# A change to a kernel

A Trainium2 kernel in Tile. Each change is traced through the code before it is run; then its result is given, and at the end why.

## The inputs

From the reference program:

~~~python
D_MODEL = 2048
BATCH = 1
SEQ = 512
DEPTH = 1
RMS_EPS = 1e-6
PLE_DIM = 256
SSD_HEAD_DIM = 64
SSD_INNER = D_MODEL
SSD_HEADS = SSD_INNER // SSD_HEAD_DIM
SSD_GROUPS = 4
SSD_STATE = 128
SSD_BC = SSD_GROUPS * SSD_STATE
SSD_CHUNK = 256
CONV_K = 4
CONV_CH = SSD_INNER + 2 * SSD_BC
POOL_WINDOWS = (2, 4, 8, 16)
POOL_WIDTH = D_MODEL
POOL_GROUPS = len(POOL_WINDOWS)
POOL_GROUP_W = POOL_WIDTH // POOL_GROUPS
ATTN_PATTERNS = ((128, 1), (512, 4), (2048, 16))
ATTN_HEAD_DIM = 128
ATTN_HEADS_PER_GROUP = 4
ATTN_HEADS = ATTN_HEADS_PER_GROUP * len(ATTN_PATTERNS)
ATTN_QKV_W = ATTN_HEADS * ATTN_HEAD_DIM
ATTN_OUT = ATTN_HEADS_PER_GROUP * ATTN_HEAD_DIM
ATTN_BLOCK = 128
N_BRANCHES = 3
IN_SIZES = (SSD_INNER, CONV_CH, SSD_HEADS,
            POOL_WIDTH, POOL_WIDTH,
            ATTN_QKV_W, ATTN_QKV_W, ATTN_QKV_W,
            ATTN_OUT,
            N_BRANCHES * D_MODEL)
N_IN = sum(IN_SIZES)
IN_SPLITS = tuple(int(s) for s in np.cumsum(IN_SIZES)[:-1])
~~~

The reference program's inputs, by name, type and shape:

~~~text
x: float32 [1, 512, 2048]
p: float32 [1, 1, 512, 256]
norm_g: float32 [1, 2048]
w_in: float32 [1, 2048, 20512]
conv_w: float32 [1, 4, 3072]
conv_b: float32 [1, 3072]
dt_bias: float32 [1, 32]
a_log: float32 [1, 32]
d_skip: float32 [1, 32]
ssd_norm_g: float32 [1, 2048]
w_br_ssd: float32 [1, 2048, 2048]
pool_w: float32 [1, 4, 512, 512]
pool_scale: float32 [1, 2048]
w_br_pool: float32 [1, 2048, 2048]
q_norm_g: float32 [1, 128]
k_norm_g: float32 [1, 128]
w_br_attn: float32 [1, 512, 2048]
w_out: float32 [1, 2048, 2048]
ple_norm_g: float32 [1, 2048]
w_ple_gate: float32 [1, 2048, 2048]
w_ple_proj: float32 [1, 256, 2048]
~~~

## The kernel

This version passes the check below.

~~~python
from collections import deque
from contextlib import ExitStack
import concourse.bass as bass
import concourse.tile as tile
from concourse import mybir
from concourse.masks import make_identity
from concourse._compat import with_exitstack
F32 = mybir.dt.float32
F32R = mybir.dt.float32r
AF = mybir.ActivationFunctionType
ALU = mybir.AluOpType
AX = mybir.AxisListType
PSUM = bass.MemoryType.PSUM
DRAM = bass.MemoryType.DRAM
L = 512
D = 2048
NT = 54
EPS = 1e-6
NEG = -3e38
SCALE = 128.0 ** -0.5
Z_SSD, XBC, BM, CM, DT = 0, 2048, 4096, 4608, 5120
U_POOL, Z_POOL, QO, KO, VO, Z_ATT, GATES = 5152, 7200, 9248, 10784, 12320, 13856, 14368
WINDOWS = (2, 4, 8, 16)
DIL = (1, 4, 4)
@with_exitstack
def hybrid_kernel(ctx: ExitStack, tc: tile.TileContext, x, p, norm_g, w_in, conv_w, conv_b, dt_bias, a_log,
                  d_skip, ssd_norm_g, w_br_ssd, pool_w, pool_scale, w_br_pool, q_norm_g, k_norm_g, w_br_attn,
                  w_out, ple_norm_g, w_ple_gate, w_ple_proj, out):
    nc = tc.nc
    V, A, G, PE = nc.vector, nc.scalar, nc.gpsimd, nc.tensor
    x, out = x[0], out[0]
    p, w_in, conv_w = p[0, 0], w_in[0], conv_w[0]
    w_br_ssd, pool_w, w_br_pool, w_br_attn = w_br_ssd[0], pool_w[0], w_br_pool[0], w_br_attn[0]
    w_out, w_ple_gate, w_ple_proj = w_out[0], w_ple_gate[0], w_ple_proj[0]
    const = ctx.enter_context(tc.tile_pool(name="const", bufs=1))
    big = ctx.enter_context(tc.tile_pool(name="big", bufs=2))
    tp = ctx.enter_context(tc.tile_pool(name="tp", bufs=NT))
    wp = ctx.enter_context(tc.tile_pool(name="wp", bufs=3))
    psum = ctx.enter_context(tc.tile_pool(name="psum", bufs=3, space=PSUM))
    dram = ctx.enter_context(tc.tile_pool(name="dram", bufs=1, space=DRAM))
    ctx.enter_context(tc.manual_schedule())
    def T(name="t", dtype=F32):
        return tp.tile([128, L], dtype, name=name, tag="t")
    def PS():
        return psum.tile([128, L], F32, name="ps", tag="s", bufs=3)
    def PG():
        return psum.tile([128, L], F32, name="pg", tag="g", bufs=5)
    def rows(t):
        return slice(t * 128, (t + 1) * 128)
    tasks, other = deque(), deque()
    now = {"t": 0}
    def step(q):
        while q:
            try:
                next(q[0])
                return
            except StopIteration:
                q.popleft()
    def tick():
        now["t"] += 1
        step(tasks)
        step(other)
    def flush():
        while tasks or other:
            tick()
    def fresh(t0, n):
        while now["t"] < t0 + n:
            yield
    plan, raws, parts = [], {}, {}
    state = {"dma": 0, "split": 0}
    EARLY = 6
    def load(n):
        while state["dma"] <= n and state["dma"] < len(plan):
            src, k, c = plan[state["dma"]]
            t = wp.tile([128, k, c], F32, name="raw", tag="raw", bufs=2)
            nc.sync.dma_start(out=t, in_=src.rearrange("(k p) c -> p k c", p=128))
            raws[state["dma"]] = t
            state["dma"] += 1
    def split(n):
        while state["split"] <= n and state["split"] < len(plan):
            i = state["split"]
            load(i)
            r = raws.pop(i)
            _, k, c = plan[i]
            if c == 32:
                hl = wp.tile([128, k, 2 * c], F32R, name="hi", tag="hi")
                A.copy(hl[:, :, 0:c], r)
                V.tensor_sub(hl[:, :, c:], r, hl[:, :, 0:c].bitcast(F32))
                parts[i] = hl
            else:
                hi = wp.tile([128, k, c], F32R, name="hi", tag="hi")
                lo = wp.tile([128, k, c], F32R, name="lo", tag="lo")
                A.copy(hi, r)
                (G if 1 < i < EARLY else V).tensor_tensor(lo, r, hi.bitcast(F32), op=ALU.subtract)
                parts[i] = (hi, lo)
            state["split"] += 1
            load(i + 2)
    jobs = []
    def product(ps, lh, ll, rh, rl, first, last):
        PE.matmul(ps, lhsT=lh, rhs=rh, start=first, stop=False)
        PE.matmul(ps, lhsT=lh, rhs=rl, start=False, stop=False)
        PE.matmul(ps, lhsT=ll, rhs=rh, start=False, stop=last)
    def job_a(w, c0, kn, xk, evac, pre=None, post=None):
        es = []
        for e in range(kn // 2):
            plan.append((w[e * 256:(e + 1) * 256, c0:c0 + L], 2, L))
            es.append(len(plan) - 1)
        def run():
            ps = {}
            for e, idx in enumerate(es):
                split(idx + (1 if idx < 4 else 2))
                hi, lo = parts.pop(idx)
                for t in range(4):
                    if e == 0:
                        ps[t] = PG()
                    for k in range(2):
                        kt = 2 * e + k
                        xh, xl = xk(kt, t)
                        product(ps[t], xh, xl, hi[:, k], lo[:, k], kt == 0, kt == kn - 1)
                if e == len(es) - 1:
                    for t in range(4):
                        evac(t, ps[t])
                    if post:
                        post()
                tick()
        jobs.append((pre, run))
    def job_b(w, c0, kn, xk, evac, pre=None, post=None, tiles=2):
        es = []
        for e in range(kn // 4):
            plan.append((w[e * 512:(e + 1) * 512, c0:c0 + tiles * 128], 4, tiles * 128))
            es.append(len(plan) - 1)
        def run():
            ps = {}
            for e, idx in enumerate(es):
                split(idx + 2)
                hi, lo = parts.pop(idx)
                for n in range(tiles):
                    if e == 0:
                        ps[n] = PG()
                    for k in range(4):
                        kt = 4 * e + k
                        xh, xl = xk(kt)
                        product(ps[n], hi[:, k, rows(n)], lo[:, k, rows(n)], xh, xl, kt == 0, kt == kn - 1)
                if e == len(es) - 1:
                    for n in range(tiles):
                        evac(n, ps[n])
                    if post:
                        post()
                tick()
        jobs.append((pre, run))
    def hook(f):
        jobs.append((f, lambda: None))
    ident = const.tile([128, 128], F32, name="ident")
    make_identity(nc, ident)
    cols = const.tile([128, 188], F32, name="cols")
    SG, PSC, PLG, CB, QK, CW, DSK = 0, 16, 32, 48, 72, 76, 172
    small = const.tile([128, 160], F32, name="small")
    small_at = {"n": 0}
    def sm(n):
        a = small_at["n"]
        small_at["n"] += n
        assert small_at["n"] <= 160
        return small[:, a:a + n]
    ss16, rt16 = sm(16), sm(16)
    ss16b, rt16b = sm(16), sm(16)
    scr16, scr16b = sm(16), sm(16)
    def rsqrt(dst, src, tmp, inv_n):
        V.tensor_scalar(src, src, inv_n, EPS, op0=ALU.mult, op1=ALU.add)
        A.activation(tmp, src, AF.Sqrt)
        V.reciprocal(dst, tmp)
        V.tensor_mul(tmp, dst, dst)
        V.tensor_mul(tmp, tmp, src)
        V.tensor_scalar(tmp, tmp, -0.5, 1.5, op0=ALU.mult, op1=ALU.add)
        V.tensor_mul(dst, dst, tmp)
    def split_to(hi, lo, src):
        A.copy(hi, src)
        V.tensor_sub(lo, src, hi.bitcast(F32))
    def split_scaled(hi, lo, ps, col):
        A.activation(hi, ps, AF.Identity, scale=col)
        V.scalar_tensor_tensor(lo, ps, col, hi.bitcast(F32), op0=ALU.mult, op1=ALU.subtract)
    def row_bcast(ap1, n, off=0):
        return bass.AP(tensor=ap1.tensor, offset=ap1.offset + off, ap=[[0, 128], [1, n]])
    ple_d = dram.tile([L, D], F32, name="ple_d")
    pT = {}
    def load_p():
        pt = []
        for i in range(2):
            t = T("p")
            nc.sync.dma_start(out=t.rearrange("q (t c) -> q t c", t=2),
                              in_=p[i * 256:(i + 1) * 256, :].rearrange("(t q) c -> q t c", q=128))
            pt.append(t)
        return pt
    xt = [[T("x") for _ in range(4)] for _ in range(4)]
    def load_xt(t):
        for j in range(4):
            nc.sync.dma_start(out=xt[t][j], in_=x[rows(t), j * L:(j + 1) * L])
    def load_columns():
        va, vb = T("va"), T("vb")
        V.memset(va[0:80, 0:128], 0.0)
        for o, ap, n in ((SG, ssd_norm_g, 16), (PSC, pool_scale, 16), (PLG, ple_norm_g, 16), (CB, conv_b, 24),
                         (QK, q_norm_g, 1), (QK + 1, k_norm_g, 1)):
            G.dma_start(out=va[o:o + n, 0:128], in_=ap[0].rearrange("(r c) -> r c", c=128))
        G.dma_start(out=vb[0:96, 0:128], in_=conv_w.rearrange("k (r c) -> (k r) c", c=128))
        for i in range(2):
            G.dma_start(out=cols[64 * i:64 * i + 64, DSK:DSK + 16],
                        in_=bass.AP(tensor=d_skip.tensor, offset=d_skip.offset + i, ap=[[0, 64], [2, 16]]))
        yield
        yield
        ps = PS()
        PE.transpose(ps[:, 0:76], va[0:76, 0:128], ident[0:76, 0:76])
        PE.transpose(ps[:, 128:224], vb[0:96, 0:128], ident[0:96, 0:96])
        V.tensor_copy(cols[:, 0:76], ps[:, 0:76])
        V.tensor_copy(cols[:, CW:CW + 96], ps[:, 128:224])
        V.tensor_mul(cols[:, QK + 2:QK + 3], cols[:, QK:QK + 1], cols[:, QK + 1:QK + 2])
    def col(o):
        return cols[:, o:o + 1]
    Hh = big.tile([128, 16, L], F32R, name="hh", tag="H")
    Hl = big.tile([128, 16, L], F32R, name="hl", tag="H")
    HT = [Hh, Hl]
    gb = []
    def warm(n):
        ps = PG()
        for _ in range(n):
            PE.matmul(ps[:, 0:128], lhsT=ident, rhs=ident, start=True, stop=True)
    def start():
        grow = T("grow")
        nc.sync.dma_start(out=grow[0:4], in_=norm_g.rearrange("o (r c) -> (o r) c", c=L))
        pt = load_p()
        load(0)
        load_xt(0)
        load(1)
        load_xt(1)
        load_xt(2)
        A.activation(scr16[:, 0:1], ident[:, 0:1], AF.Sqrt)
        def g_rows(j):
            ps = PG()
            PE.matmul(ps, lhsT=ident[0:4, j:j + 1].to_broadcast([4, 128]), rhs=grow[0:4], start=True, stop=True)
            gb.append(T("gb"))
            A.copy(gb[j], ps)
        warm(4)
        for kt in range(2):
            ps = PS()
            for t in range(4):
                c = (t % 2) * 256 + kt * 128
                PE.transpose(ps[:, rows(t)], pt[t // 2][:, c:c + 128], ident)
            pT[kt] = T("ph", F32R), T("pl", F32R)
            split_to(*pT[kt], ps)
        split(0)
        g_rows(0)
        g_rows(1)
        for j in range(2, 4):
            gb.append(T("gb"))
            G.dma_start(out=gb[j], in_=row_bcast(norm_g, L, j * L))
        load_xt(3)
    def x_sq(t):
        for j in range(4):
            sq = T("sq")
            A.activation(sq, xt[t][j], AF.Square, accum_out=ss16[:, 4 * t + j:4 * t + j + 1])
    def x_scale(t):
        V.tensor_reduce(rt16b[:, t:t + 1], ss16[:, 4 * t:4 * t + 4], axis=AX.X, op=ALU.add)
        rsqrt(rt16[:, t:t + 1], rt16b[:, t:t + 1], scr16[:, t:t + 1], 1.0 / D)
        for j in range(4):
            if j >= 2:
                G.tensor_scalar(xt[t][j], xt[t][j], rt16[:, t:t + 1], 1.0, op0=ALU.mult, op1=ALU.mult)
                G.tensor_tensor(xt[t][j], xt[t][j], gb[j], op=ALU.mult)
            else:
                V.scalar_tensor_tensor(xt[t][j], xt[t][j], rt16[:, t:t + 1], gb[j], op0=ALU.mult, op1=ALU.mult)
    def x_turn(t):
        for j in range(4):
            ps = PS()
            for k in range(4):
                PE.transpose(ps[:, rows(k)], xt[t][j][:, rows(k)], ident)
            pv = ps.rearrange("q (k c) -> q k c", k=4)
            hv, lv = Hh[:, 4 * j:4 * j + 4, rows(t)], Hl[:, 4 * j:4 * j + 4, rows(t)]
            A.copy(hv, pv)
            V.tensor_sub(lv, pv, hv.bitcast(F32))
    def x_norm():
        split(2)
        x_scale(1)
        x_sq(2)
        yield
        x_turn(0)
        split(3)
        x_scale(2)
        x_sq(3)
        yield
        x_turn(1)
        split(4)
        x_scale(3)
        yield
        x_turn(2)
        x_turn(3)
    def hk(kt):
        return HT[0][:, kt], HT[1][:, kt]
    def hkt(kt, t):
        return HT[0][:, kt, rows(t)], HT[1][:, kt, rows(t)]
    def ple_evac(j):
        def f(t, ps):
            o = T("ple")
            if t % 4:
                V.tensor_copy(o, ps)
            else:
                A.copy(o, ps)
            nc.sync.dma_start(out=ple_d[rows(t), j * L:(j + 1) * L], in_=o)
        return f
    hook(start)
    hook(lambda: (x_sq(0), split(1), x_scale(0), x_sq(1)))
    hook(lambda: tasks.append(x_norm()))
    for j in range(4):
        job_a(w_ple_proj, j * L, 2, lambda kt, t: (pT[kt][0][:, rows(t)], pT[kt][1][:, rows(t)]), ple_evac(j))
    hook(flush)
    hook(lambda: tasks.append(load_columns()))
    qT, kT, vv, oo, stat = {}, {}, {}, {}, {}
    masks = {}
    def make_masks():
        m = T("mask")
        masks["t"] = m
        G.memset(m, 0.0)
        G.affine_select(out=m[:, 0:128], in_=m[:, 0:128], compare_op=ALU.is_ge, fill=NEG, base=0,
                        pattern=[[1, 128]], channel_multiplier=-1)
        G.affine_select(out=m[:, 128:256], in_=m[:, 128:256], compare_op=ALU.is_ge, fill=NEG, base=0,
                        pattern=[[-1, 128]], channel_multiplier=1)
        G.affine_select(out=m[:, 256:384], in_=m[:, 256:384], compare_op=ALU.is_ge, fill=NEG, base=0,
                        pattern=[[-1, 128]], channel_multiplier=1)
        v = m[:, 384:388]
        V.tensor_reduce(v, ident.rearrange("q (a c) -> q c a", c=4), axis=AX.X, op=ALU.max)
        V.tensor_scalar(v, v, -NEG, NEG, op0=ALU.mult, op1=ALU.add)
        mv = m[:, 256:384].rearrange("q (a c) -> q a c", c=4)
        V.tensor_tensor(mv, mv, v[:, None, :].to_broadcast([128, 32, 4]), op=ALU.min)
    def qk_evac(raw, ss):
        def f(t, ps):
            q, sq = T("q"), T("sq")
            A.copy(q, ps)
            G.tensor_tensor(sq, q, q, op=ALU.mult)
            V.tensor_reduce(ss[:, 4 * t:4 * t + 4], sq.rearrange("q (h d) -> q h d", h=4), axis=AX.X, op=ALU.add)
            raw[t] = q
        return f
    def qk_norm(gi, raw, ss, rt, tmp, dst, is_k):
        rsqrt(rt, ss, tmp, 1.0 / 128)
        for t in range(4):
            qv = raw[t].rearrange("q (h d) -> q h d", h=4)
            V.tensor_mul(qv, qv, rt[:, 4 * t:4 * t + 4][:, :, None].to_broadcast([128, 4, 128]))
        yield
        yield
        r = DIL[gi]
        for h in range(4):
            ps = PS()
            for t in range(4):
                PE.transpose(ps[:, rows(t)], raw[t][:, rows(h)], ident)
            o = T("kT" if is_k else "qT")
            ov, iv = o, ps
            if r > 1:
                ov = o.rearrange("q (r i) -> q i r", r=r)
                iv = ps.rearrange("q (i r) -> q i r", r=r)
            if is_k:
                A.activation(ov, iv, AF.Identity, scale=col(QK + 2))
            else:
                A.copy(ov, iv)
            dst[gi, h] = o
            if h % 2 == 1:
                yield
    def attn_core(gi, t0):
        yield from fresh(t0, 2)
        nm, den = stat[gi]
        r = DIL[gi]
        for h in range(4):
            oo[gi, h] = T("o")
        for b in range(4):
            wide = gi == 0 and b > 0
            kw = 256 if wide else 128
            nh = L // kw
            k0 = (b - 1) * 128 if wide else b * 128
            if gi == 2:
                mask = masks["t"][:, 256:384]
            elif wide:
                mask = masks["t"][:, 0:256]
            else:
                mask = masks["t"][:, 128:256]
            es = []
            mx = sm_mx[:, 0:4]
            for z in range(4 // nh):
                ps = PS()
                for hh in range(nh):
                    h = z * nh + hh
                    PE.matmul(ps[:, hh * kw:(hh + 1) * kw], lhsT=qT[gi, h][:, rows(b)],
                              rhs=kT[gi, h][:, k0:k0 + kw], start=True, stop=True)
                e = T("e")
                ev = e.rearrange("q (h k) -> q h k", h=nh)
                V.tensor_add(ev, ps.rearrange("q (h k) -> q h k", h=nh),
                             mask[:, None, :].to_broadcast([128, nh, kw]))
                V.tensor_reduce(mx[:, z * nh:(z + 1) * nh], ev, axis=AX.X, op=ALU.max)
                es.append(e)
            V.tensor_scalar(nm[:, 4 * b:4 * b + 4], mx, -SCALE, None, op0=ALU.mult)
            for z in range(4 // nh):
                for hh in range(nh):
                    c = 4 * b + z * nh + hh
                    ev = es[z][:, hh * kw:(hh + 1) * kw]
                    A.activation(ev, ev, AF.Exp, bias=nm[:, c:c + 1], scale=SCALE, accum_out=den[:, c:c + 1])
            yield
            ets = []
            for z in range(4 // nh):
                ps = PS()
                for i in range(4):
                    PE.transpose(ps[:, rows(i)], es[z][:, rows(i)], ident)
                et = T("et")
                if z == 0:
                    A.copy(et, ps)
                else:
                    V.tensor_copy(et, ps)
                ets.append(et)
            yield
            ps = PS()
            for h in range(4):
                z, hh = divmod(h, nh)
                nk = kw // 128
                for kb in range(nk):
                    PE.matmul(ps[:, rows(h)], lhsT=vv[gi, k0 // 128 + kb][:, rows(h)],
                              rhs=ets[z][:, rows(hh * nk + kb)], start=kb == 0, stop=kb == nk - 1)
            for h in range(4):
                if gi == 0:
                    ov, iv = oo[gi, h][:, rows(b)], ps[:, rows(h)]
                else:
                    ov, iv = oo[gi, h].rearrange("q (i r) -> q r i", r=4)[:, b], ps[:, rows(h)]
                if h % 2:
                    V.tensor_copy(ov, iv)
                else:
                    A.copy(ov, iv)
            yield
        if gi == 2:
            other.append(combine())
    sm_mx = sm(4)
    for gi in range(3):
        stat[gi] = (sm(16), sm(16)) if gi == 0 else None
    st_more = const.tile([128, 64], F32, name="st_more")
    stat[1] = (st_more[:, 0:16], st_more[:, 16:32])
    stat[2] = (st_more[:, 32:48], st_more[:, 48:64])
    hook(make_masks)
    def v_perm(gi):
        def f(kt, t):
            if gi == 0:
                return hkt(kt, t)
            return tuple(HT[i][:, kt].rearrange("q (i r) -> q r i", r=4)[:, t] for i in range(2))
        return f
    def v_evac(gi):
        def f(t, ps):
            v = T("v")
            if t % 2:
                V.tensor_copy(v, ps)
            else:
                A.copy(v, ps)
            vv[gi, t] = v
        return f
    def attention(gi):
        rq, rk = {}, {}
        job_a(w_in, QO + gi * L, 16, hkt, qk_evac(rq, ss16),
              post=lambda: tasks.append(qk_norm(gi, rq, ss16, rt16, scr16, qT, False)))
        job_a(w_in, KO + gi * L, 16, hkt, qk_evac(rk, ss16b),
              post=lambda: tasks.append(qk_norm(gi, rk, ss16b, rt16b, scr16b, kT, True)))
        job_a(w_in, VO + gi * L, 16, v_perm(gi), v_evac(gi), post=lambda: tasks.append(attn_core(gi, now["t"])))
    for gi in range(3):
        attention(gi)
    zs_att, Ya = {}, {}
    def za_evac(j):
        def f(n, ps):
            z = T("za")
            A.activation(z, ps, AF.Silu)
            zs_att[2 * j + n] = z
        return f
    w_d = dram.tile([12, L], F32, name="w_d")
    def combine():
        rw = {}
        for gi in range(3):
            r = DIL[gi]
            for s in range(2):
                ps = PS()
                for b in range(4):
                    PE.transpose(ps[0:4, rows(b)], stat[gi][s][:, 4 * b:4 * b + 4], ident)
                o = T("st")
                ov, iv = o[0:4], ps[0:4]
                if r > 1:
                    ov = ov.rearrange("q (i r) -> q r i", r=r)
                    iv = iv.rearrange("q (r i) -> q r i", r=r)
                A.copy(ov, iv)
                rw[gi, s] = o
            yield
        m = T("mn")
        V.tensor_tensor(m[0:4], rw[0, 0][0:4], rw[1, 0][0:4], op=ALU.min)
        V.tensor_tensor(m[0:4], m[0:4], rw[2, 0][0:4], op=ALU.min)
        for gi in range(3):
            V.tensor_sub(rw[gi, 0][0:4], m[0:4], rw[gi, 0][0:4])
            A.activation(rw[gi, 0][0:4], rw[gi, 0][0:4], AF.Exp)
            G.tensor_tensor(rw[gi, 1][0:4], rw[gi, 0][0:4], rw[gi, 1][0:4], op=ALU.mult)
        yield
        z = rw[0, 1]
        V.tensor_add(z[0:4], z[0:4], rw[1, 1][0:4])
        V.tensor_add(z[0:4], z[0:4], rw[2, 1][0:4])
        for i in range(4):
            V.reciprocal(z[0:4, rows(i)], z[0:4, rows(i)])
            yield
        for gi in range(3):
            V.tensor_mul(rw[gi, 0][0:4], rw[gi, 0][0:4], z[0:4])
            G.dma_start(out=w_d[4 * gi:4 * gi + 4, :], in_=rw[gi, 0][0:4])
        yield
        yield
        for h in range(4):
            for gi in range(3):
                wb = T("wb")
                nc.sync.dma_start(out=wb, in_=row_bcast(w_d, L, (4 * gi + h) * L))
                rw[gi, h, "b"] = wb
            yield
            for gi in range(3):
                (V if gi == 0 else G).tensor_tensor(oo[gi, h], oo[gi, h], rw[gi, h, "b"], op=ALU.mult)
            yield
            o = oo[0, h]
            V.tensor_add(o, o, oo[1, h])
            V.tensor_add(o, o, oo[2, h])
            V.tensor_mul(o, o, zs_att[h])
            Ya[h] = o
    for j in range(2):
        job_b(w_in, Z_ATT + j * 256, 16, hk, za_evac(j))
    conv = {}
    def conv_evac(ct0):
        def f(n, ps):
            ct = ct0 + n
            a = T("cv")
            A.activation(a, ps, AF.Identity, bias=col(CB + ct), scale=col(CW + 72 + ct))
            for s in range(1, 4):
                V.scalar_tensor_tensor(a[:, s:], ps[:, :L - s], col(CW + (3 - s) * 24 + ct), a[:, s:],
                                       op0=ALU.mult, op1=ALU.add)
            A.activation(a, a, AF.Silu)
            conv[ct] = a
        return f
    dts = {}
    acT_d = dram.tile([128, 128], F32, name="acT_d")
    eaT_d = dram.tile([128, 128], F32, name="eaT_d")
    def dt_prep():
        d0 = T("dt0")
        dts["bias"], dts["a"] = d0[:, 0:32], d0[:, 32:64]
        dts["d0"] = d0
        for o, ap in ((0, dt_bias), (32, a_log)):
            nc.sync.dma_start(out=d0[:, o:o + 32], in_=row_bcast(ap, 32))
        A.activation(dts["a"], dts["a"], AF.Exp)
        c = T("tri")
        dts["c"] = c
        G.memset(c, 1.0)
        G.affine_select(out=c[:, 0:128], in_=c[:, 0:128], compare_op=ALU.is_ge, fill=0.0, base=0,
                        pattern=[[1, 128]], channel_multiplier=-1)
        dts["tri"], dts["one"] = c[:, 0:128], c[:, 128:256]
    hook(dt_prep)
    def dt_evac(ps):
        o = T("dtf")
        A.copy(o[0:64], ps[0:64])
        other.append(dt_task(o))
    def dt_task(o):
        d1, d2 = T("dt1"), T("dt2")
        d0 = dts["d0"]
        dt, da, acum, ea = (d1[:, rows(i)] for i in range(4))
        dec, etot, t1, t2 = (d2[:, rows(i)] for i in range(4))
        t3, t4 = d0[:, rows(1)], d0[:, rows(2)]
        dts.update(dt=dt, acum=acum, ea=ea, dec=dec, etot=etot)
        yield
        yield
        ps = PS()
        for c in range(4):
            PE.transpose(ps[:, c * 64:c * 64 + 64], o[0:64, rows(c)], ident[0:64, 0:64])
        cv = lambda a: a.rearrange("q (c h) -> q c h", c=4)
        bc = lambda a: a[:, None, :].to_broadcast([128, 4, 32])
        pv = ps[:, 0:256].rearrange("q (c s h) -> q c s h", c=4, s=2)
        V.tensor_tensor(cv(t1), pv[:, :, 0], bc(dts["bias"]), op=ALU.add)
        V.tensor_tensor(cv(t1), pv[:, :, 1], cv(t1), op=ALU.add)
        V.scalar_tensor_tensor(t2, t1, -1.0, t1, op0=ALU.mult, op1=ALU.max)
        A.activation(t2, t2, AF.Exp, scale=-1.0)
        yield
        V.tensor_scalar(t3, t2, 2.0, None, op0=ALU.add)
        V.reciprocal(t4, t3)
        V.tensor_mul(t2, t2, t4)
        V.tensor_mul(t3, t2, t2)
        yield
        V.tensor_scalar(t4, t3, 1.0 / 17, None, op0=ALU.mult)
        for k in (15, 13, 11, 9, 7, 5, 3):
            V.scalar_tensor_tensor(t4, t4, 1.0 / k, t3, op0=ALU.add, op1=ALU.mult)
        yield
        V.scalar_tensor_tensor(t4, t4, 1.0, t2, op0=ALU.add, op1=ALU.mult)
        V.tensor_scalar(t1, t1, 0.0, None, op0=ALU.max)
        V.scalar_tensor_tensor(dt, t4, 2.0, t1, op0=ALU.mult, op1=ALU.add)
        V.scalar_tensor_tensor(cv(da), cv(dt), -1.0, bc(dts["a"]), op0=ALU.mult, op1=ALU.mult)
        yield
        yield
        ps = PS()
        PE.matmul(ps[:, 0:128], lhsT=dts["tri"], rhs=da, start=True, stop=True)
        PE.matmul(ps[:, 128:256], lhsT=dts["one"], rhs=da, start=True, stop=True)
        V.tensor_copy(acum, ps[:, 0:128])
        A.activation(ea, ps[:, 0:128], AF.Exp)
        A.activation(etot, ps[:, 128:256], AF.Exp)
        V.tensor_sub(dec, ps[:, 128:256], acum)
        A.activation(dec, dec, AF.Exp)
        yield
        yield
        ps = PS()
        PE.transpose(ps[:, 0:128], acum, ident)
        PE.transpose(ps[:, 128:256], ea, ident)
        V.tensor_copy(t1, ps[:, 0:128])
        V.tensor_copy(t2, ps[:, 128:256])
        G.dma_start(out=acT_d[:, :], in_=t1)
        G.dma_start(out=eaT_d[:, :], in_=t2)
    btok, cbm = {}, {}
    def ssd_prep(t0):
        yield from fresh(t0, 2)
        for j in range(4):
            bt, ct = conv[16 + j], conv[20 + j]
            ps = PS()
            for c in range(4):
                PE.transpose(ps[:, rows(c)], bt[:, rows(c)], ident)
            btok[j] = T("btok")
            A.copy(btok[j], ps)
            ps = PS()
            for c in range(4):
                PE.matmul(ps[:, rows(c)], lhsT=bt[:, rows(c)], rhs=ct[:, rows(c)], start=True, stop=True)
            cbm[j] = T("cbm")
            V.tensor_mul(cbm[j].rearrange("q (c l) -> q c l", c=4), ps.rearrange("q (c l) -> q c l", c=4),
                         dts["tri"][:, None, :].to_broadcast([128, 4, 128]))
            yield
    bcs, bc_at = {}, {"n": 0}
    def load_bc(n):
        while bc_at["n"] <= min(n, 15):
            j, c = divmod(bc_at["n"], 4)
            b = [T("bc"), T("bc")]
            r = c * 32 + 8 * j
            for i in range(2):
                nc.sync.dma_start(out=b[i], in_=row_bcast(acT_d, L, (r + 4 * i) * 128))
            if c > 0:
                e = T("eb")
                for i in range(2):
                    nc.sync.dma_start(out=e[64 * i:64 * i + 64].rearrange("q (r l) -> q r l", r=4),
                                      in_=bass.AP(tensor=eaT_d.tensor, offset=eaT_d.offset + (r + i) * 128,
                                                  ap=[[0, 64], [256, 4], [1, 128]]))
                b.append(e)
            bcs[bc_at["n"]] = b
            bc_at["n"] += 1
    def ssd_core(j, t0):
        S = None
        hv = lambda a: a.rearrange("q (h d) -> q h d", h=8)
        def hb(name, c):
            return dts[name][:, c * 32 + 8 * j:c * 32 + 8 * j + 8][:, :, None].to_broadcast([128, 8, 64])
        st = {}
        def front(c):
            load_bc(4 * j + c + 2)
            bc = bcs.pop(4 * j + c)
            ps = PS()
            for k in range(4):
                PE.transpose(ps[:, rows(k)], conv[4 * j + k][:, rows(c)], ident)
            xtok, xdt, xdec = T("xtok"), T("xdt"), None
            A.copy(xtok, ps)
            G.tensor_tensor(hv(xdt), hv(xtok), hb("dt", c), op=ALU.mult)
            if c < 3:
                xdec = T("xdec")
                G.tensor_tensor(hv(xdec), hv(xdt), hb("dec", c), op=ALU.mult)
            for i in range(2):
                for h in range(4):
                    n = c * 32 + 8 * j + 4 * i + h
                    V.tensor_scalar(bc[i][:, rows(h)], bc[i][:, rows(h)], dts["acum"][:, n:n + 1], 0.0,
                                    op0=ALU.subtract, op1=ALU.min)
                A.activation(bc[i], bc[i], AF.Exp)
            st[c] = (bc, xdt, xdec)
        load_bc(4 * j)
        yield from fresh(t0, 2)
        front(0)
        yield
        for c in range(4):
            if c < 3:
                front(c + 1)
                yield
            bc, xdt, xdec = st.pop(c)
            for i in range(2):
                bv = bc[i].rearrange("q (h l) -> q h l", h=4)
                V.tensor_mul(bv, bv, cbm[j][:, rows(c)][:, None, :].to_broadcast([128, 4, 128]))
            if c > 0:
                po = PS()
                for k in range(4):
                    PE.matmul(po[:, rows(k)], lhsT=S[:, rows(k)], rhs=conv[20 + j][:, rows(c)],
                              start=True, stop=True)
                y = bc[2]
                V.tensor_mul(y, po, y)
            if c < 3:
                pst = PS()
                PE.matmul(pst, lhsT=btok[j][:, rows(c)], rhs=xdec, start=True, stop=True)
                if c == 0:
                    S = T("S")
                    V.tensor_copy(S, pst)
                else:
                    V.tensor_mul(hv(S), hv(S), hb("etot", c))
                    V.tensor_add(S, S, pst)
            yield
            pd = PS()
            for h in range(8):
                q = slice(64 * (h % 2), 64 * (h % 2) + 64)
                PE.matmul(pd[q, rows(h // 2)], lhsT=xdt[:, h * 64:h * 64 + 64], rhs=bc[h // 4][:, rows(h % 4)],
                          start=True, stop=True)
            if c > 0:
                V.tensor_add(y, y, pd)
            else:
                y = pd
            for k in range(4):
                o = conv[4 * j + k][:, rows(c)]
                V.scalar_tensor_tensor(o, o, col(DSK + 4 * j + k), y[:, rows(k)], op0=ALU.mult, op1=ALU.add)
            ssd_done[j] = c
            yield
    ssd_done = {}
    dt_job_entry = len(plan)
    plan.append((w_in[:, DT:DT + 32], 16, 32))
    def dt_run():
        split(dt_job_entry + 2)
        hl = parts.pop(dt_job_entry)
        ps = PG()
        for kt in range(16):
            xh, xl = hk(kt)
            PE.matmul(ps[0:64], lhsT=hl[:, kt], rhs=xh, start=kt == 0, stop=False)
            PE.matmul(ps[0:64], lhsT=hl[:, kt], rhs=xl, start=False, stop=kt == 15)
        dt_evac(ps)
        tick()
    jobs.append((None, dt_run))
    for ct in range(16, 24, 2):
        job_b(w_in, XBC + ct * 128, 16, hk, conv_evac(ct),
              post=(lambda: tasks.append(ssd_prep(now["t"]))) if ct == 22 else None)
    for j in range(4):
        for i in range(2):
            ct = 4 * j + 2 * i
            job_b(w_in, XBC + ct * 128, 16, hk, conv_evac(ct),
                  post=(lambda j=j: tasks.append(ssd_core(j, now["t"]))) if i else None)
    Y, Yh, Yl, sq_sum = conv, {}, {}, {}
    def z_evac(kt0):
        def f(n, ps):
            kt = kt0 + n
            assert ssd_done[kt // 4] == 3
            z = T("zs")
            A.activation(z, ps, AF.Silu)
            y = Y[kt]
            V.tensor_mul(y, y, z)
            A.activation(z, y, AF.Square)
            if kt == 0:
                sq_sum["t"] = z
            else:
                G.tensor_tensor(sq_sum["t"], sq_sum["t"], z, op=ALU.add)
        return f
    for kt in range(0, 16, 2):
        job_b(w_in, Z_SSD + kt * 128, 16, hk, z_evac(kt))
    def y_norm():
        yield
        s, r, v = sq_sum["t"], T("r"), T("v")
        ps = PS()
        PE.matmul(ps, lhsT=dts["one"], rhs=s, start=True, stop=True)
        V.tensor_scalar(v, ps, 1.0 / D, EPS, op0=ALU.mult, op1=ALU.add)
        A.activation(s, v, AF.Sqrt)
        for i in range(4):
            V.reciprocal(r[:, rows(i)], s[:, rows(i)])
        V.tensor_mul(s, r, r)
        V.tensor_mul(s, s, v)
        V.tensor_scalar(s, s, -0.5, 1.5, op0=ALU.mult, op1=ALU.add)
        V.tensor_mul(r, r, s)
        yield
        for k0 in range(0, 16, 3):
            ks = range(k0, min(k0 + 3, 16))
            for kt in ks:
                V.scalar_tensor_tensor(Y[kt], Y[kt], col(SG + kt), r, op0=ALU.mult, op1=ALU.mult)
            for kt in ks:
                Yh[kt], Yl[kt] = T("yh", F32R), T("yl", F32R)
                A.copy(Yh[kt], Y[kt])
                (V if kt % 3 == 0 else G).tensor_tensor(Yl[kt], Y[kt], Yh[kt].bitcast(F32), op=ALU.subtract)
            yield
    hook(lambda: tasks.append(y_norm()))
    m, gs, done = {}, {}, {i: 0 for i in range(16)}
    def gate_job(br, f):
        def ev(n, ps):
            g = T("g")
            A.activation(g, ps, AF.Sigmoid)
            gs[2 * f + n] = g
        job_b(w_in, GATES + br * D + f * 256, 16, hk, ev)
    def br_job(w, kn, xk, f, first, pre=None):
        def ev(n, ps):
            i = 2 * f + n
            done[i] += 1
            g = gs.pop(i)
            V.tensor_mul(g, g, ps)
            if first:
                m[i] = g
            else:
                G.tensor_tensor(m[i], m[i], g, op=ALU.add)
        job_b(w, f * 256, kn, xk, ev, pre=pre)
    def merge(br, w, kn, xk, first, pre=None, after_gates=None):
        gate_job(br, 0)
        for f in range(8):
            if f < 7:
                gate_job(br, f + 1)
            if f == 6 and after_gates:
                hook(after_gates)
            br_job(w, kn, xk, f, first, pre=pre if f == 0 else None)
    merge(0, w_br_ssd, 16, lambda kt: (Yh[kt], Yl[kt]), True, pre=flush)
    Yah = {}
    def ya_split():
        for h in range(4):
            a, b = T("yah", F32R), T("yal", F32R)
            split_to(a, b, Ya[h])
            Yah[h] = (a, b)
            yield
    hook(lambda: tasks.append(ya_split()))
    merge(2, w_br_attn, 4, lambda kt: Yah[kt], False, pre=flush)
    inv = const.tile([128, 16], F32, name="inv")
    def make_inv():
        for t in range(16):
            G.memset(inv[:, t:t + 1], 1.0 / (t + 1))
    hook(make_inv)
    Yp, Yph = {}, {}
    def pool_group(g):
        w = WINDOWS[g]
        u, zp, pl = {}, {}, {}
        def u_evac(i):
            def f(n, ps):
                u[2 * i + n] = T("u")
                A.copy(u[2 * i + n], ps)
            return f
        def pooled():
            for k in range(4):
                s = u[k]
                d = 1
                while d < w:
                    s2 = T("s")
                    V.tensor_copy(s2[:, 0:d], s[:, 0:d])
                    V.tensor_add(s2[:, d:], s[:, d:], s[:, :L - d])
                    s = s2
                    d *= 2
                q = T("q")
                V.scalar_tensor_tensor(q, s, 1.0 / w, u[k], op0=ALU.mult, op1=ALU.subtract)
                V.tensor_mul(s[:, 0:w - 1], s[:, 0:w - 1], inv[:, 0:w - 1])
                V.tensor_sub(q[:, 0:w - 1], s[:, 0:w - 1], u[k][:, 0:w - 1])
                a, b = T("plh", F32R), T("pll", F32R)
                split_to(a, b, q)
                pl[k] = (a, b)
                yield
        def zp_evac(i):
            def f(n, ps):
                zp[2 * i + n] = T("zp")
                A.activation(zp[2 * i + n], ps, AF.Silu)
            return f
        def lin_evac(i):
            def f(n, ps):
                k = 2 * i + n
                kt = 4 * g + k
                V.scalar_tensor_tensor(zp[k], ps, col(PSC + kt), zp[k], op0=ALU.mult, op1=ALU.mult)
                Yp[kt] = zp[k]
            return f
        for i in range(2):
            job_b(w_in, U_POOL + g * L + i * 256, 16, hk, u_evac(i),
                  post=(lambda: tasks.append(pooled())) if i else None)
        for i in range(2):
            job_b(w_in, Z_POOL + g * L + i * 256, 16, hk, zp_evac(i))
        for i in range(2):
            job_b(pool_w[g], i * 256, 4, lambda kt: pl[kt], lin_evac(i), pre=flush)
    for g in range(4):
        pool_group(g)
    def yp_split():
        for kt in range(16):
            a, b = T("yph", F32R), T("ypl", F32R)
            split_to(a, b, Yp[kt])
            Yph[kt] = (a, b)
            if kt % 2:
                yield
    hook(lambda: tasks.append(yp_split()))
    MT = {}
    def m_split():
        for i in range(16):
            assert done[i] == 3
            split_to(MT["h"][:, i], MT["l"][:, i], m[i])
            if i % 2:
                yield
    def after_gates():
        MT["h"] = big.tile([128, 16, L], F32R, name="mh", tag="H")
        MT["l"] = big.tile([128, 16, L], F32R, name="ml", tag="H")
        tasks.append(m_split())
    merge(1, w_br_pool, 16, lambda kt: Yph[kt], False, pre=flush, after_gates=after_gates)
    hook(flush)
    xn, Xh, Xl = {}, {}, {}
    def load_x(j):
        for t in range(4):
            xn[t, j] = T("xn")
            nc.sync.dma_start(out=xn[t, j], in_=x[rows(t), j * L:(j + 1) * L])
    def wo_evac(j):
        def f(t, ps):
            V.tensor_add(xn[t, j], xn[t, j], ps)
            sq = T("sq")
            A.activation(sq, xn[t, j], AF.Square, accum_out=ss16[:, 4 * t + j:4 * t + j + 1])
        return f
    def xn_task(j):
        yield
        for k in range(4):
            kt = 4 * j + k
            ps = PS()
            for t in range(4):
                PE.transpose(ps[:, rows(t)], xn[t, j][:, rows(k)], ident)
            Xh[kt], Xl[kt] = T("xh", F32R), T("xl", F32R)
            split_scaled(Xh[kt], Xl[kt], ps, col(PLG + kt))
            if k == 1:
                yield
        if j == 3:
            V.tensor_reduce(rt16b[:, 0:4], ss16.rearrange("q (t j) -> q t j", t=4), axis=AX.X, op=ALU.add)
            rsqrt(rt16[:, 0:4], rt16b[:, 0:4], scr16[:, 0:4], 1.0 / D)
    for j in range(4):
        job_a(w_out, j * L, 16, lambda kt, t: (MT["h"][:, kt, rows(t)], MT["l"][:, kt, rows(t)]), wo_evac(j),
              pre=lambda j=j: load_x(j), post=lambda j=j: tasks.append(xn_task(j)))
    ple = {}
    def load_ple(j):
        for t in range(4):
            ple[t] = T("ple")
            nc.sync.dma_start(out=ple[t], in_=ple_d[rows(t), j * L:(j + 1) * L])
    def gate_evac(j):
        def f(t, ps):
            s = T("sg")
            n = 2 if j == 3 and t == 3 else 1
            w = L // n
            for i in range(n):
                c = slice(i * w, (i + 1) * w)
                A.activation(s[:, c], ps[:, c], AF.Sigmoid, scale=rt16[:, t:t + 1])
                V.tensor_mul(s[:, c], s[:, c], ple[t][:, c])
                V.tensor_add(xn[t, j][:, c], xn[t, j][:, c], s[:, c])
                eng = nc.sync if j == 3 else G
                eng.dma_start(out=out[rows(t), j * L + i * w:j * L + (i + 1) * w], in_=xn[t, j][:, c])
        return f
    for j in range(4):
        job_a(w_ple_gate, j * L, 16, lambda kt, t: (Xh[kt][:, rows(t)], Xl[kt][:, rows(t)]), gate_evac(j),
              pre=(lambda j=j: load_ple(j)))
    for pre, run in jobs:
        if pre:
            pre()
        run()
    flush()
_INS = ['x', 'p', 'norm_g', 'w_in', 'conv_w', 'conv_b', 'dt_bias', 'a_log', 'd_skip', 'ssd_norm_g', 'w_br_ssd',
        'pool_w', 'pool_scale', 'w_br_pool', 'q_norm_g', 'k_norm_g', 'w_br_attn', 'w_out', 'ple_norm_g',
        'w_ple_gate', 'w_ple_proj']
_OUTS = [((1, 512, 2048), 'float32')]
def kernel(**inputs):
    import numpy as _np
    import concourse.bacc as _bacc
    import concourse.tile as _tile
    from concourse import mybir as _mybir
    from concourse.bass_utils import run_bass_kernel_spmd as _run
    nc = _bacc.Bacc("TRN2", target_bir_lowering=False, num_devices=1)
    arrays, args = {}, []
    for name in _INS:
        a = _np.ascontiguousarray(inputs[name])
        arrays[f"in_{name}_dram"] = a
        args.append(nc.dram_tensor(f"in_{name}_dram", a.shape, _mybir.dt.from_np(a.dtype), kind="ExternalInput").ap())
    for i, (shape, dtype) in enumerate(_OUTS):
        dt = _mybir.dt.from_np(_np.dtype(dtype))
        args.append(nc.dram_tensor(f"out_{i}_dram", shape, dt, kind="ExternalOutput").ap())
    with _tile.TileContext(nc) as tc:
        hybrid_kernel(tc, *args)
    r = _run(nc, [arrays], core_ids=[0])
    got = tuple(r.results[0][f"out_{i}_dram"] for i in range(len(_OUTS)))
    return got[0]
~~~

## The check

Each version is built for the chip and then run in the instruction-level simulator with its race detector on. The run must end, and the outputs must be finite and agree with the reference within bounds. A version can fail by a data race, a semaphore race, a deadlock, NaN or inf, wrong values, a read of memory that it has not written, or a refusal by the build. The simulator fills memory that was never written with NaN and refuses most reads of bytes that still belong to an earlier tile. Tile gives a tile its slot at its first write; tiles of one tag take their slots in the order in which the code first writes them, while other ready work may be reordered; a deadlock over slots is found when the kernel is built.

## Change 1, to the kernel above

~~~diff
--- before.py
+++ after.py
@@ -14,7 +14,7 @@
 DRAM = bass.MemoryType.DRAM
 L = 512
 D = 2048
-NT = 54
+NT = 52
 EPS = 1e-6
 NEG = -3e38
 SCALE = 128.0 ** -0.5
@@ -72,7 +72,7 @@
     def load(n):
         while state["dma"] <= n and state["dma"] < len(plan):
             src, k, c = plan[state["dma"]]
-            t = wp.tile([128, k, c], F32, name="raw", tag="raw", bufs=2)
+            t = wp.tile([128, k, c], F32, name="raw", tag="raw", bufs=3)
             nc.sync.dma_start(out=t, in_=src.rearrange("(k p) c -> p k c", p=128))
             raws[state["dma"]] = t
             state["dma"] += 1
@@ -94,7 +94,7 @@
                 (G if 1 < i < EARLY else V).tensor_tensor(lo, r, hi.bitcast(F32), op=ALU.subtract)
                 parts[i] = (hi, lo)
             state["split"] += 1
-            load(i + 2)
+            load(i + 3)
     jobs = []
     def product(ps, lh, ll, rh, rl, first, last):
         PE.matmul(ps, lhsT=lh, rhs=rh, start=first, stop=False)
~~~

### Trace

1. Hunks in order.
   - `NT = 54` becomes `NT = 52`: pool `tp`, tag "t", tiles of 512 fp32 (2048 B per partition), two slots fewer.
   - `tag="raw", bufs=2` becomes `bufs=3`: pool `wp`, one more 4096 B slot.
   - `load(i + 2)` becomes `load(i + 3)`: the weight DMA is issued one plan entry further ahead.

2. Does the space still close? Bytes per partition:
   - const: 512 (ident) + 768 (cols, 752 padded) + 640 (small) + 256 (st_more) + 64 (inv) = 2240.
   - big: 2 × 32768 = 65536.
   - tp: 52 × 2048 = 106496.
   - wp: raw 3 × 4096, hi 3 × 4096, lo 3 × 4096 = 36864.
   
   The sum is 211136. The old sum is 2240 + 65536 + 110592 + 32768 = 211136, the same. The Trainium skill's SBUF page gives about 208 KiB usable. It fits with about 1,700 B over.

3. Does the deeper raw prefetch overrun three slots? In `start`, `load(0)` and `load(1)` run, then `split(0)` pops raw 0, reads it, and `load(3)` issues 2 and 3. Raws 1, 2, 3 are outstanding; raw 3 takes the slot of raw 0, whose readers `A.copy(hi, r)` and the subtract precede it in code. A middle trip `split(10)` pops 10 and leaves 11, 12, 13. At the end `state["dma"] < len(plan)` stops the loads. The plan is complete before the jobs run, so no index is missing. Three slots suffice.

4. Are 52 "t" slots enough? A tile is live from its first write to its last access in code. First candidate is merge 0. At the evacuation of `gate_job(0, 7)`: Yh and Yl 32, Ya 4 (read later by `ya_split`), m 12 (f = 0..5), gs 12..15 = 4. The total is 52. The last two `br_job` evacuations reuse g as `m[i]`, so nothing is added. Exactly full, with no waiter beyond it.

5. Next candidate: the pool groups. In group 3, m 16 and Yp 12 stand; during `pooled` at k = 3 there are pl 8, u 1, about two s tiles, one q. The zp tiles arrive as that task ends. That stays near 44 at most.

6. Next: `yp_split` beside merge 1. The last `lin_evac` job leaves m 16 and Yp 16. The hook appends `yp_split`, with `tasks` already emptied by the `pre=flush` of the lin jobs. The jobs then run `gate_job(1, 0)` and `gate_job(1, 1)`, since in `merge` both come before `br_job(..., 0)` with `pre=flush`. Each has kn // 4 = 4 entries and one `tick()` per entry.

7. Ticks by hand. `yp_split` yields after odd kt, so tick n handles kt = 2n − 2 and 2n − 1.
   - Tick 1: kt 0, 1. Entering kt 0: m 16 + Yp 16; a and b bring 34, and Yp[0] then ends.
   - Tick 4 (kt 6, 7): the first gate job has just evacuated, gs 2. At kt 7: 16 + 9 + 16 + 2 = 43.
   - Tick 8 (kt 14, 15): the second gate job's `evac(n, ps[n])` runs before `tick()`, so gs is 4. At kt 14: m 16 + Yp 2 + pairs 30 + gs 4 = 52, full. Yp[14] then ends, giving 51.
   - kt 15: `a` is written by `A.copy(hi, src)`, giving 52. `b` is first written by `V.tensor_sub(lo, src, hi.bitcast(F32))`, which reads Yp[15], still live. That is tile 53.

8. Can any of the 52 be released before `b` is written? Yp[15] ends only with that same subtract. The m tiles last until `m_split`. The four g tiles end in `br_job` evacuations, which follow matmuls over all 16 kt, including `Yph[15]` with its unwritten lo half. The other Yph pairs are read by all eight `br_job`s. The gate tiles come before `b` in code order, so they cannot yield their slots. Every release depends on `b`: a cycle. With 54 slots the count of 53 fitted.

9. Remaining places: `y_norm` reaches Ya 4 + Y[15] 1 + 32 + gs 4 = 41. Merge 2 holds m 16, Yah 8, gs 4. The attention and SSD stretches were not fully summed; an overflow there would be the same kind of fault. No new operand, engine or PSUM bank appears.

10. Weighing: the raw ring and the byte total close. The slot count at kt 15 of `yp_split` is fixed by code order, so it is certain on every schedule. The forecast is that the build finds a deadlock over the "t" slots.

Verdict before the run: it deadlocks (chance of passing: 3 in 100).

### Result

The version deadlocked.

~~~text
DeadlockException: Deadlock detected!
Tile raw_13828 (needed by I-13829, InstDMACopy from kernel.py::76) is waiting for a slot of tag 'raw' (without tag= or offset=, a tile's tag is its name) of pool 'wp' (bufs=3); all of that tag's slots are held by raw_13710, raw_13748, raw_13786.
Tile ypl_13821 (needed by I-13823, InstTensorTensor from kernel.py::177) is waiting for a slot of tag 't' of pool 'tp' (bufs=52); all of that tag's slots are held by g_13654, g_13656, g_13812, g_13814, g_7701, g_7703, g_7887, g_7889, g_8142, g_8144, g_8392, g_8394, g_8642, g_8644, g_8892, g_8894, g_9142, g_9144, g_9392, g_9394, yph_13540, yph_13544, yph_13578, yph_13582, yph_13616, yph_13620, yph_13658, yph_13662, yph_13698, yph_13702, yph_13736, yph_13740, yph_13774, yph_13778, yph_13816, yph_13820, ypl_13541, ypl_13545, ypl_13579, ypl_13583, ypl_13617, ypl_13621, ypl_13659, ypl_13663, ypl_13 [cut]
If the tiles on a line above must be live at the same time, raise bufs= for their tag or give some of them another tag.
  line 954, in kernel: with _tile.TileContext(nc) as tc:
~~~

## Trying a fix

Steps 7 and 8 found this fault: ypl_13821 is `b` at kt 15, the 53rd tile against bufs=52; raw_13828 is stuck behind it. The holder list is cut. Step 9 missed `gate_evac`: xn 16, Xh/Xl 32, ple 4 and `sg` also make 53.

~~~diff
--- before.py
+++ after.py
@@ -863,5 +863,5 @@
             split_to(a, b, Yp[kt])
             Yph[kt] = (a, b)
-            if kt % 2:
+            if kt % 4 == 3:
                 yield
     hook(lambda: tasks.append(yp_split()))
@@ -914,12 +914,11 @@
     def gate_evac(j):
         def f(t, ps):
-            s = T("sg")
             n = 2 if j == 3 and t == 3 else 1
             w = L // n
             for i in range(n):
                 c = slice(i * w, (i + 1) * w)
-                A.activation(s[:, c], ps[:, c], AF.Sigmoid, scale=rt16[:, t:t + 1])
-                V.tensor_mul(s[:, c], s[:, c], ple[t][:, c])
-                V.tensor_add(xn[t, j][:, c], xn[t, j][:, c], s[:, c])
+                A.activation(ps[:, c], ps[:, c], AF.Sigmoid, scale=rt16[:, t:t + 1])
+                V.tensor_mul(ple[t][:, c], ps[:, c], ple[t][:, c])
+                V.tensor_add(xn[t, j][:, c], xn[t, j][:, c], ple[t][:, c])
                 eng = nc.sync if j == 3 else G
                 eng.dma_start(out=out[rows(t), j * L + i * w:j * L + (i + 1) * w], in_=xn[t, j][:, c])
~~~

With four kt per tick, kt 15 falls in tick 4, where only two gate tiles exist: 16 + 1 + 32 + 2 = 51. Merge 1 then peaks at 16 + 32 + 4 = 52. The sigmoid stays fp32 in PSUM and the product reuses `ple[t]`, so the tail also holds 52. No SBUF is added. The new risks are the in-place PSUM write and a slot count with no spare; a pass is likely. Chance of passing: 90 in 100.

The patched version passed the check.

The run confirms that both "t" peaks now fit 52 slots; the patched version was not run on a chip. The patch cures the fault for the check, with `NT = 52` and the deeper raw ring kept. It gives up part of the spread of `yp_split` over the gate jobs' ticks, and holds each `ps` through the multiply. The `gate_evac` hunk was not tested alone, so its need rests on the count.

## Why change 1 failed

The deciding rule, that the tiles of one tag which must be live together may not outnumber its bufs, comes from the message's closing advice. A tile whose release depends on the waiting write cannot lend its slot, so the build finds a cycle. `NT = 54` left one slot above both peaks. The same rule covers `gate_evac`, a shortage that the first run never reached.

On a chip. The build stops while the instructions are being ordered, so no program exists and nothing reaches a chip.

The trace in hindsight. The forecast was right. Steps 7 and 8 decided it, and the message shows what they predicted. The printed part of its list has 20 g tiles (16 of m, 4 gates) and 16 yph. Recounting the 211136 B of step 2 and the 41 of `y_norm` in step 9 gives the same numbers.

Step 9 is incomplete: its "Remaining places" omit the final phase. The attention and SSD stretches it left unsummed are settled by the patched version, which fits there with its 52 slots. The trace named no second fault.

To carry over. When a shared tag loses slots, count the live tiles at each peak up to the last phase, including how the yields of a task line up with the evacuations of the jobs ticking it, and count a split's source, hi and lo as live together.
